# A change to a kernel

A Trainium2 kernel in raw Bass. Each change is traced through the code before it is run; then its result is given, and at the end why.

## The inputs

From the reference program:

~~~python
D_MODEL = 1024
BATCH = 1
SEQ = 1024
DEPTH = 1
DEC_BATCH = 8
DEC_SEQ = 1
PAST_LEN = 2048
PAGE_SIZE = 128
N_HEADS = 8
KV_HEADS = 2
HEADS_PER_GROUP = N_HEADS // KV_HEADS
HEAD_DIM = 64
Q_DIM = N_HEADS * HEAD_DIM
KV_DIM = KV_HEADS * HEAD_DIM
CMP_LEN = 32
CMP_STRIDE = 16
CMP_HID = 2 * HEAD_DIM
SEL_LEN = 64
N_SEL_BLOCKS = 16
WINDOW = 512
Q_BLOCK = 128
GM_GROUPS = 4
GM_CHUNK = 128
GM_DIM = D_MODEL // 2
GM_GROUP_DIM = GM_DIM // GM_GROUPS
D_FF = -(-8 * D_MODEL // (3 * 256)) * 256
PLE_DIM = 256
N_BUCKETS = 32
MAX_DISTANCE = 128
EPS = 1e-6
NEG_INF = -1e30
FORCE_SCORE = 1e6
IN_DIM = Q_DIM + 6 * KV_DIM + 3 * N_HEADS + 2 * GM_DIM + 2 * D_MODEL
kernel_name = 'nsa_gmlp_parallel_hybrid_step'
~~~

The reference program's inputs, by name, type and shape:

~~~text
x_prompt: float32 [1, 1024, 1024]
x_sample: float32 [8, 1, 1024]
cache_cmp_kv: float32 [1, 160, 128, 2, 2, 64]
cache_slc_kv: float32 [1, 160, 128, 2, 2, 64]
state_win_kv: float32 [1, 8, 512, 2, 2, 64]
page_table: int32 [8, 16]
p_prompt: float32 [1, 1, 1024, 256]
p_sample: float32 [1, 8, 1, 256]
rel_bias: float32 [32, 8]
ln_mix_pre: float32 [1, 1024]
w_in: float32 [1, 1024, 4376]
cmp_pe_k: float32 [1, 32, 64]
cmp_w1_k: float32 [1, 2048, 128]
cmp_w2_k: float32 [1, 128, 64]
cmp_pe_v: float32 [1, 32, 64]
cmp_w1_v: float32 [1, 2048, 128]
cmp_w2_v: float32 [1, 128, 64]
gm_ln_g: float32 [1, 512]
gm_ln_b: float32 [1, 512]
gm_ws: float32 [1, 4, 128, 128]
gm_bs: float32 [1, 4, 128]
w_branch_nsa: float32 [1, 512, 1024]
w_branch_gm: float32 [1, 512, 1024]
w_out: float32 [1, 1024, 1024]
ln_mix_post: float32 [1, 1024]
ln_ffn_pre: float32 [1, 1024]
w_ffn_gate: float32 [1, 1024, 2816]
w_ffn_up: float32 [1, 1024, 2816]
w_ffn_down: float32 [1, 2816, 1024]
ln_ffn_post: float32 [1, 1024]
w_ple: float32 [1, 256, 1024]
w_ple_gate: float32 [1, 1024, 1024]
ln_ple_post: float32 [1, 1024]
~~~

## The kernel

This version passes the check below. Parts that the changes do not touch are left out, as marked.

~~~python
import itertools
from contextlib import ExitStack
import concourse.bass as bass
from concourse import mybir
F32 = mybir.dt.float32
F32R = mybir.dt.float32r
I32 = mybir.dt.int32
ALU = mybir.AluOpType
ACT = mybir.ActivationFunctionType
AX = mybir.AxisListType.X
P = 128
D = 1024
T = 1024
B = 8
N = T + B
NT = 3
NW = N // NT
DC = D // P
TT = T // P
# ... lines 20 to 47 left out
class Stage:
# ... lines 49 to 53 left out
    def sems(self, names):
        new = [self.k.nc.alloc_semaphore(f"{self.name}_{n}") for n in names.split()]
        self.mine += new
        return new
    def psum(self, what, shape):
        return self.stack.enter_context(self.k.nc.psum_tensor(f"{self.name}_{what}", shape, F32))
# ... lines 60 to 64 left out
def build(nc, g, out, scratch, kept):
    with ExitStack() as ctx:
# ... lines 67 to 89 left out
        k.E = place("E", "E", [P, 5632])
# ... lines 91 to 95 left out
        k.R1 = sb("R1", [P, N])
        k.ident = sb("ident", [P, P])
        k.ones = sb("ones", [P, P])
# ... lines 99 to 126 left out
        k.MX = chunks(k.Z[:, 8 * N:16 * N], 8)
# ... lines 128 to 133 left out
        k.sq = chunks(k.E[:, 2 * N:4 * N], 2)
        k.ssq = k.E[:, 4 * N:5 * N]
# ... lines 136 to 151 left out
        flat = k.HL[:].rearrange("p c t -> p (c t)")
        k.w1h = flat[:, 0:4096].rearrange("p (kv c m) -> p kv c m", kv=2, c=16)
        k.TRL = flat[:, 4096:8192].rearrange("p (kv c x) -> p kv c x", kv=2, c=8)
        k.TRH = k.HH[:].rearrange("p c t -> p (c t)")[:, 4096:8192].rearrange("p (kv c x) -> p kv c x", kv=2, c=8)
        k.w1l = k.WS[:].rearrange("p a b c m -> p (a b c m)").rearrange("p (kv c m) -> p kv c m", kv=2, c=16)
        k.spilled, k.og_back, k.q_back = (ctx.enter_context(nc.semaphore(x)) for x in ("spilled", "og_back", "q_back"))
# ... lines 158 to 161 left out
        k.NB = k.E[:, 2304:4352].rearrange("p (h j) -> p h j", h=H)
        k.BC = k.E[:, 4352:5304].rearrange("p (h m) -> p h m", h=H)
# ... lines 164 to 169 left out
        project(k)
        compress(k)
        forget_semaphores(k)
        sample_attention(k)
        prompt_attention(k)
        forget_semaphores(k)
        merge(k)
        out_projection(k)
        ffn(k)
        ple(k)
        store_y(k)
def load_x(k):
    nc, g = k.nc, k.g
    with Stage(k, "load") as st:
        xtok = k.Z[:, 0:9 * D].rearrange("p (t f) -> p t f", f=D)
        ps = st.psum("ps", [P, 3, 1024])
        tb = st.psum("tb", [P, 2, 512])
        x_in = st.sems(" ".join(f"x_in_{t}" for t in range(9)))
        gains_turned, gains_out, near_in, repeated, row_done, row_out, pid_done, eye_in, const_in, ones_set, transposed, copied_even, copied_odd, rel_in, rel_sub, pid_in, pid_mul, squared = st.sems(
            "gains_turned gains_out near_in repeated row_done row_out pid_done eye_in const_in ones_set transposed copied_even copied_odd rel_in rel_sub pid_in pid_mul squared")
        SQ = [k.Hr[:, D * t:D * (t + 1)] for t in range(TT)] + [k.E[:, 0:D]]
# ... lines 191 to 195 left out
        spread = k.sel[0:16, 40:168].rearrange("p (i s) -> p i s", i=16)
# ... lines 197 to 203 left out
        def _(sp):
            sp.dma_start(k.ident[:], g["eye"]).then_inc(eye_in, 16)
            for t in range(TT):
# ... lines 207 to 209 left out
                if t == 3:
                    for i, n in enumerate(("ln_mix_pre", "ln_mix_post", "ln_ffn_pre", "ln_ffn_post", "ln_ple_post")):
# ... lines 212 to 217 left out
            sp.dma_start(k.scratch.rearrange("h n -> (h n)").rearrange("(a p x) -> p a x", p=P, x=384),
                         row.unsqueeze(1).to_broadcast([P, H, 384])).then_inc(k.rows_stored, 16)
# ... lines 220 to 222 left out
        def _(act):
            act.dma_start(k.relb[0:32, :], g["rel_bias"]).then_inc(rel_in, 16)
            act.dma_start(far, g["rel_bias"][31:32, :].to_broadcast([32, H])).then_inc(rel_in, 16)
# ... lines 226 to 228 left out
            for t in (0, 1, 2, 3, 4, 5, 8, 6, 7):
                m = P if t < TT else B
                act.wait_ge(x_in[t], 16)
                nc.scalar.activation(SQ[t][0:m], xtok[0:m, t, :], ACT.Square, accum_out=k.tiny[0:m, t:t + 1]).then_inc(squared, 1)
# ... lines 233 to 239 left out
        def _(pe):
            pe.wait_ge(eye_in, 16)
            for t in range(9):
# ... lines 243 to 250 left out
                if t == 1:
                    pe.wait_ge(pid_mul, 3)
                    nc.tensor.matmul(tb[:, 0, 0:B], spread, pages_f, start=True, stop=True).then_inc(pid_done, 1)
# ... lines 254 to 256 left out
                if t == 6:
                    pe.wait_ge(const_in, 80)
                    pe.wait_ge(pid_mul, 4)
                    nc.tensor.transpose(tb[:, 0, 16:56], rows, k.ident[0:40, 0:40]).then_inc(gains_turned, 1)
        @block.vector
        def _(dve):
            nc.vector.memset(k.ones[:], 1.0 / D).then_inc(ones_set, 1)
# ... lines 264 to 298 left out
class SquareSum:
    def __init__(self, k, st):
        self.k = k
        self.go, self.squared, self.summed = st.sems("ssq_go ssq_squared ssq_summed")
# ... lines 303 to 306 left out
    def square(self, act, chunk, m, s):
        act.wait_ge(self.summed, m + 1)
        act.sem_inc(self.go, 1)
        self.k.nc.scalar.activation(tokens(self.k.sq[:, s, :]), chunk, ACT.Square).then_inc(self.squared, 1)
# ... lines 311 to 315 left out
def norm_stage(k, name, src, residual=None, onto=None, spill=False, known=False):
    nc = k.nc
    with Stage(k, name) as st:
        ps = st.psum("ps", [P, NT, 512])
        squared, summed, mean, inverse, root, scaled, added_pool, added, spilled = st.sems(
            "squared summed mean inverse root scaled added_pool added spilled")
        sq, ssq = k.sq, k.ssq
# ... lines 323 to 342 left out
        def _(pe):
# ... lines 344 to 347 left out
            last.then_inc(mean, 1)
        @block.vector
        def _(dve):
            for c in range(0 if known else DC):
                dve.wait_ge(squared, c + 1)
                if c == 0:
                    nc.vector.tensor_copy(ssq, sq[:, 0, :]).then_inc(summed, 1)
                else:
                    dve.wait_ge(summed, c)
                    nc.vector.tensor_tensor(ssq, ssq, sq[:, c % 2, :], ALU.add).then_inc(summed, 1)
            dve.wait_ge(mean, 1)
            nc.vector.tensor_scalar(tokens(rstd), ps[:, :, 0:NW], EPS, None, ALU.add).then_inc(inverse, 1)
            dve.wait_ge(inverse, 1)
            nc.vector.reciprocal(rstd, rstd).then_inc(inverse, 1)
            dve.wait_ge(root, 1)
# ... lines 363 to 387 left out
class NormSplit:
    def __init__(self, k, st, gain, rstd):
        self.k, self.gain, self.rstd = k, gain, rstd
        self.scaled, self.hi_done, self.lo_done = st.sems("h_scaled h_hi h_lo")
        self.ring = chunks(k.E[:, 2 * N:5 * N], 3)
    def vector(self, dve):
        k, nc = self.k, self.k.nc
        def scale(c):
            if c >= 3:
                dve.wait_ge(self.lo_done, c - 2)
            nc.vector.scalar_tensor_tensor(out=self.ring[:, c % 3, :], in0=k.X[:, c, :], scalar=k.gains[:, self.gain, c:c + 1],
                                           in1=self.rstd, op0=ALU.mult, op1=ALU.mult).then_inc(self.scaled, 1)
        scale(0)
        scale(1)
        for c in range(DC):
            dve.wait_ge(self.hi_done, c + 1)
            nc.vector.tensor_tensor(k.HL[:, c, :], self.ring[:, c % 3, :], k.HH[:, c, :].bitcast(F32),
                                    ALU.subtract).then_inc(self.lo_done, 1)
            if c + 2 < DC:
                scale(c + 2)
    def scalar(self, act):
        for c in range(DC):
            act.wait_ge(self.scaled, c + 1)
            self.k.nc.scalar.activation(self.k.HH[:, c, :], self.ring[:, c % 3, :], ACT.Copy).then_inc(self.hi_done, 1)
class GainSplit:
    def __init__(self, k, st, gain, src):
        self.k, self.gain, self.src = k, gain, src
        self.hi_done, self.lo_done = st.sems("h_hi h_lo")
    def scalar(self, act, c):
        k = self.k
        k.nc.scalar.activation(k.HH[:, c, :], self.src[:, c, :], ACT.Copy, scale=k.gains[:, self.gain, c:c + 1]).then_inc(self.hi_done, 1)
    def vector(self, dve, c):
        k = self.k
        dve.wait_ge(self.hi_done, c + 1)
        k.nc.vector.scalar_tensor_tensor(out=k.HL[:, c, :], in0=self.src[:, c, :], scalar=k.gains[:, self.gain, c:c + 1],
                                         in1=k.HH[:, c, :].bitcast(F32), op0=ALU.mult, op1=ALU.subtract).then_inc(self.lo_done, 1)
def weight(ap, at, cols=P):
    return ap[:, bass.ds(at, cols)].rearrange("(c p) m -> p c m", p=P)
def row_sums(k, ps, sq, first=True, last=True):
    for t in range(9):
        m = P if t < TT else B
        x = k.nc.tensor.matmul(ps[0:m, t:t + 1], sq[:, t * P:t * P + m], k.ones[:, 0:1], start=first, stop=last)
    return x
# ... lines 431 to 437 stand in the diff
        self.k = k
        self.rs = k.tiny[:, 0:9]
        self.cleared, self.mean, self.inverse, self.rooted = st.sems(" ".join(f"{name}_{x}" for x in ("cleared", "mean", "inverse", "rooted")))
    def clear(self, dve):
        self.k.nc.vector.memset(self.rs[:, TT:TT + 1], 1.0).then_inc(self.cleared, 1)
    def vector(self, dve, ps):
        nc = self.k.nc
        dve.wait_ge(self.cleared, 1)
        dve.wait_ge(self.mean, 1)
        nc.vector.tensor_scalar(self.rs[:, 0:TT], ps[:, 0:TT], EPS, None, ALU.add).then_inc(self.inverse, 1)
        nc.vector.tensor_scalar(self.rs[0:B, TT:TT + 1], ps[0:B, TT:TT + 1], EPS, None, ALU.add).then_inc(self.inverse, 1)
        dve.wait_ge(self.inverse, 2)
        nc.vector.reciprocal(self.rs, self.rs).then_inc(self.inverse, 1)
    def scalar(self, act):
        act.wait_ge(self.inverse, 3)
        self.k.nc.scalar.activation(self.rs, self.rs, ACT.Sqrt).then_inc(self.rooted, 1)
def gemm_tile(k, acc, s, src, nk):
    for c in range(nk):
        for n in range(NT):
            last = k.nc.tensor.matmul(acc[:, s, n, 0:NW], k.W[:, s, c, :], src[:, c, n * NW:(n + 1) * NW],
                                      start=(c == 0), stop=(c == nk - 1))
    return last
def split_tile(k, acc, s, ws, hi, lo, nk, first=0, more=False, wait=None):
    for c in range(first, nk):
        if wait is not None:
            wait[0].wait_ge(wait[1], c + 1)
        for part, src in ((0, hi), (0, lo), (1, hi)):
            for n in range(NT):
                last = k.nc.tensor.matmul(acc[:, s, n, 0:NW], k.WS[:, ws, part, c, :], src[:, c, n * NW:(n + 1) * NW],
                                          start=(c == 0 and part == 0 and src is hi), stop=(c == nk - 1 and part == 1 and not more))
    return last
def split_weights(k, pool, s, ws, nk, hi_done, count, split_done):
    w = k.W[:, s, 0:nk, :]
    k.nc.gpsimd.tensor_copy(k.WS[:, ws, 0, 0:nk, :], w).then_inc(hi_done, 1)
    pool.wait_ge(hi_done, count + 1)
    k.nc.gpsimd.tensor_tensor(k.WS[:, ws, 1, 0:nk, :], w, k.WS[:, ws, 0, 0:nk, :].bitcast(F32),
                              ALU.subtract).then_inc(split_done, 1)
def project(k):
    nc, g, out, w = k.nc, k.g, k.out, k.g["w_in"]
    NG = 4
    with Stage(k, "proj") as st:
        acc = st.psum("acc", [P, 2, NT, 512])
        tp = st.psum("tp", [P, 2, 512])
        mm_done, acc_free, acted, tr_done, tp_free, hi_done, split_done, split_half, inverse, rooted, spilled, samples_copied = st.sems(
            "mm_done acc_free acted tr_done tp_free hi_done split_done split_half inverse rooted spilled samples_copied")
        gm_in, w_turned, w_masked, stats, norm, v_ready, biased, gated, smp_t, smp, v_stored = st.sems(
            "gm_in w_turned w_masked stats norm v_ready biased gated smp_t smp v_stored")
        h = GainSplit(k, st, 0, k.XA)
        rs = k.tiny[:, 0:9]
        tmp_kv = chunks(k.E[:, 0:2 * N], 2)
        tmp_v = chunks(k.ONr[:, 0:2 * N], 2)
        mix = k.ONr[:, 0:2048].rearrange("p (b t) -> p b t", b=2)
# ... lines 490 to 519 left out
        def _(sp):
            sp.dma_start(k.kept, k.Z[:, 13104:21360]).then_inc(spilled, 16)
            for j, (kind, i) in enumerate(tiles):
# ... lines 523 to 525 left out
                sp.wait_ge(split_done, j - 1)
# ... lines 527 to 532 left out
                if j == 6:
                    sp.wait_ge(spilled, 16)
                    sp.wait_ge(h.lo_done, DC)
                    sp.dma_start(gb, g["gm_ln_g"].to_broadcast([P, GM])).then_inc(gm_in, 16)
                    sp.dma_start(bb, g["gm_ln_b"].to_broadcast([P, GM])).then_inc(gm_in, 16)
# ... lines 538 to 557 left out
            sp.wait_ge(mm_done, at["gm", 3] + 1)
# ... lines 559 to 562 left out
            sp.wait_ge(mm_done, at["q", 2] + 1)
            sp.dma_start(k.w1[:, 1], g["cmp_w1_v"].rearrange("(c p) m -> p c m", p=P)).then_inc(k.w1_in, 16)
            sp.wait_ge(mm_done, at["q", 3] + 1)
# ... lines 566 to 569 left out
        def _(pool):
            pool.wait_ge(k.wfull[0], base[0] + full[0])
            for b in range(2):
                c = slice(4 * b, 4 * b + 4)
                nc.gpsimd.tensor_copy(k.WS[:, 0, 0, c, :], k.W[:, 0, c, :]).then_inc(hi_done, 1)
                pool.wait_ge(hi_done, b + 1)
                nc.gpsimd.tensor_tensor(k.WS[:, 0, 1, c, :], k.W[:, 0, c, :], k.WS[:, 0, 0, c, :].bitcast(F32),
                                        ALU.subtract).then_inc(split_half if b == 0 else split_done, 1)
            for j in range(1, len(tiles)):
                x = j % 2
                pool.wait_ge(k.wfull[x], base[x] + full[j])
                if j >= 2:
                    pool.wait_ge(mm_done, at[tiles[j - 2]] + 1)
                split_weights(k, pool, x, x, DC, hi_done, j + 1, split_done)
# ... lines 584 to 587 left out
        def _(pe):
            def turn(x):
# ... lines 590 to 594 left out
                pe.wait_ge(acc_free, at[x] + 1)
                for q in range(3):
                    pe.wait_ge(tp_free, n + q - 1)
                    bank = (n + q) % 2
                    if q < 2:
                        for t in range(4):
                            last = nc.tensor.transpose(tp[:, bank, t * P:t * P + m], tmp[0:m, (4 * q + t) * P:(4 * q + t + 1) * P],
                                                       k.ident[0:m, 0:m])
                    else:
                        last = nc.tensor.transpose(tp[0:B, bank, 0:m], tmp[0:m, T:N], k.ident[0:m, 0:m])
                    last.then_inc(tr_done, 1)
            def spread():
                pe.wait_ge(rooted, 1)
                for q in range(3):
                    if q == 2:
# ... lines 610 to 620 stand in the diff
                if kind == "gm":
                    if i == 0:
                        pe.wait_ge(v_ready, 1)
                        pe.wait_ge(w_masked, 1)
                    pe.wait_ge(acc_free, u - 1)
                    flat = acc[:, u % 2].rearrange("p n w -> p (n w)")
                    for t in range(TT):
                        last = nc.tensor.matmul(flat[:, t * P:(t + 1) * P], k.vtok[:, t, i * P:(i + 1) * P], wT[:, i, :],
                                                start=True, stop=True)
                    last.then_inc(mm_done, 1)
                    if i == 0:
                        for q in range(NG):
                            last = nc.tensor.transpose(tp[:, 1, q * B:(q + 1) * B], k.vtok[0:B, TT, q * P:(q + 1) * P],
                                                       k.ident[0:B, 0:B])
# ... lines 635 to 637 left out
                if u >= 2:
                    pe.wait_ge(acc_free, u - 1)
                if j == 0:
                    pe.wait_ge(split_half, 1)
                    split_tile(k, acc, 0, 0, k.HH, k.HL, 4, more=True, wait=(pe, h.lo_done))
                    pe.wait_ge(split_done, 1)
                    split_tile(k, acc, 0, 0, k.HH, k.HL, DC, first=4, wait=(pe, h.lo_done)).then_inc(mm_done, 1)
                    spread()
                    continue
                pe.wait_ge(split_done, j + 1)
                split_tile(k, acc, u % 2, j % 2, k.HH, k.HL, DC).then_inc(mm_done, 1)
# ... lines 649 to 657 left out
        def _(act):
            def copy(x):
                n = 3 + 3 * turned.index(x)
                kind, i = x
                for q in range(3):
# ... lines 663 to 666 left out
                    if kind == "gate":
                        if q < 2:
                            nc.scalar.activation(k.gtok[:, t, :], four[:, :, 0:24], ACT.Copy).then_inc(tp_free, 1)
                        else:
                            nc.scalar.activation(k.gfm[:], tmp_kv[0:24, 0, T:N], ACT.Copy).then_inc(tp_free, 1)
                    else:
                        to = k.kvtok if kind == "kv" else k.vtok
                        f = slice(i * P, (i + 1) * P)
                        if q < 2:
                            nc.scalar.activation(to[:, t, f], four, ACT.Copy).then_inc(tp_free, 1)
                        else:
                            nc.scalar.activation(to[0:B, TT, f], src[0:B, 0:P], ACT.Copy).then_inc(tp_free, 1)
# ... lines 679 to 681 left out
            nc.scalar.activation(rs, rs, ACT.Sqrt).then_inc(rooted, 1)
            for c in range(4, DC):
                h.scalar(act, c)
            for q in range(3):
                act.wait_ge(tr_done, q + 1)
                a, n = (512 * q, 512) if q < 2 else (T, B)
                nc.scalar.activation(k.R1[:, a:a + n], tp[:, q % 2, 0:n], ACT.Copy).then_inc(tp_free, 1)
            for u, x in enumerate(users):
# ... lines 690 to 692 left out
                if x in acts:
                    act.wait_ge(acc_free, u + 1)
# ... lines 695 to 707 left out
        def _(dve):
# ... lines 709 to 726 left out
            def mixed(u):
# ... lines 728 to 800 left out
def prompt_rows(k):
# ... lines 802 to 804 left out
    for i, n in enumerate("kv"):
        to = k.E[:, 2048 * i:2048 * (i + 1)].rearrange("p (s r d) -> p s r d", s=2, r=16)
# ... lines 807 to 810 left out
def compress(k):
    nc, g = k.nc, k.g
    with Stage(k, "cmp") as st:
        tp = st.psum("tp", [P, 4, 512])
        pre = st.psum("pre", [P, 2, 512])
# ... lines 816 to 1008 left out
def sample_attention(k):
    nc, g = k.nc, k.g
    R = B * H
    with Stage(k, "smp") as st:
        tp = st.psum("tp", [P, 2, 512])
# ... lines 1014 to 1016 left out
        nb_in, cmp_set, bc_set, edge, keys_hi, keys_lo, keys_lo1, before_in, cleared, placed, qs_placed, q_ready, wide, gate_rows, gp_turned, group_out, scored_cmp, negated, exped_cmp, inverted_cmp, scaled, turned_cmp, turned_out, imp1, imp1_out, imp, imp_out, ranked, spread, mask_out, gates_done, gates_out, new_done, new_out = st.sems(
            "nb_in cmp_set bc_set edge keys_hi keys_lo keys_lo1 before_in cleared placed qs_placed q_ready wide gate_rows gp_turned group_out scored_cmp negated exped_cmp inverted_cmp scaled turned_cmp turned_out "
            "imp1 imp1_out imp imp_out ranked spread mask_out gates_done gates_out new_done new_out")
        win_done, turned, act_copied, dve_copied, self_done, scored, minimum, win_min, exped, selves, totals, pv_done, o_part, o_turned, o_done, zeroed = st.sems(
# ... lines 1021 to 1052 left out
        before = on[1][0:R, 592:856]
# ... lines 1054 to 1302 left out
        def _(dve):
# ... lines 1304 to 1367 left out
            def attention_constants():
# ... lines 1369 to 1377 left out
                first = k.gtok[:, 0, :].rearrange("p (h r) -> p h r", r=3)[:, :, 0]
# ... lines 1379 to 1441 left out
def prompt_attention(k):
    nc = k.nc
    S = 8 * TT
    with Stage(k, "att") as st:
        sS = st.psum("slc", [P, 1024])
        sW = st.psum("win", [P, 1024])
        tp = st.psum("tp", [P, 3, 512])
        op = st.psum("op", [P, 512])
        q_hi, q_ready, scored_s, scored_w, biased, neg_s, neg_w, exp_s, exp_w, factor_s, factor_w, p_ready, pt_done, act_copied, dve_copied, pv_done, o_copied, cleared, x_back = st.sems(
# ... lines 1451 to 1453 left out
        flat = [xr[:, 4128:5920], k.Hr[:, 3584:5376], k.Hr[:, 5376:7168]]
# ... lines 1455 to 1732 left out
def merge(k):
    nc, g, w = k.nc, k.g, k.g["w_in"]
    with Stage(k, "merge") as st:
        acc = st.psum("acc", [P, 2, NT, 512])
        gates_done, branch_done, scaled, sig, gated, merged, hi_done, split_half, split_done, bw_hi, bw_done, b_hi, b_lo = st.sems(
# ... lines 1738 to 1791 left out
        def _(pool):
            pool.wait_ge(k.first_in, 32)
            for b in range(2):
                c = slice(4 * b, 4 * b + 4)
                nc.gpsimd.tensor_copy(k.WS[:, 0, 0, c, :], first_gate[:, c, :]).then_inc(hi_done, 1)
                pool.wait_ge(hi_done, b + 1)
                nc.gpsimd.tensor_tensor(k.WS[:, 0, 1, c, :], first_gate[:, c, :], k.WS[:, 0, 0, c, :].bitcast(F32),
                                        ALU.subtract).then_inc(split_half if b == 0 else split_done, 1)
# ... lines 1800 to 1833 left out
        def _(dve):
# ... lines 1835 to 1843 left out
            for u, (j, m) in enumerate(tiles):
# ... lines 1845 to 1847 left out
                nc.vector.tensor_tensor(tokens(SA[:, u % 2, :]), acc[:, 0, :, 0:NW], tokens(k.R1[:]), ALU.mult).then_inc(scaled, 1)
# ... lines 1849 to 1852 left out
                if j == 1:
                    nc.vector.tensor_tensor(tokens(k.MT[:, m, :]), tokens(SA[:, u % 2, :]), acc[:, 1, :, 0:NW], ALU.mult).then_inc(gated, 1)
                else:
                    if m >= 2:
                        dve.wait_ge(merged, m - 1)
                    nc.vector.tensor_tensor(tokens(TM[:, u % 2, :]), tokens(SA[:, u % 2, :]), acc[:, 1, :, 0:NW], ALU.mult).then_inc(gated, 1)
                    dve.wait_ge(gated, u + 1)
                    nc.vector.tensor_tensor(k.MT[:, m, :], k.MT[:, m, :], TM[:, u % 2, :], ALU.add).then_inc(merged, 1)
            dve.wait_ge(merged, 8)
def one(ap, m):
    return tokens(ap[:, bass.ds(m, 1), :].rearrange("p a t -> p (a t)"))
# ... lines 1864 to 1872 stand in the diff
        k.wcount[1] += 5 * 16
        block = st.block()
        @block.sync
        def _(sp):
            for m in range(1, 8):
                if m >= 3:
                    sp.wait_ge(split_done, m - 2)
                sp.dma_start(k.W[:, m % 2, :, :], weight(g["w_out"], m * P)).then_inc(k.wfull[m % 2], 16)
                if m == 2:
                    sp.wait_ge(m_lo, DC)
                    sp.dma_start(k.Z[:, 0:DC * N], k.kept).then_inc(x_back, 16)
            sp.wait_ge(split_done, 6)
            sp.dma_start(k.W[:, 0, :, :], weight(g["w_ffn_gate"], 0)).then_inc(k.wfull[0], 16)
            sp.wait_ge(split_done, 7)
            sp.dma_start(k.W[:, 1, :, :], weight(g["w_ffn_up"], 0)).then_inc(k.wfull[1], 16)
            sp.wait_ge(x_back, 16)
        @block.gpsimd
        def _(pool):
            for m in range(1, 9):
                pool.wait_ge(k.wfull[m % 2], base[m % 2] + 16 * ((m + 1) // 2 if m % 2 else m // 2))
                if m >= 2:
                    pool.wait_ge(mm_done, m - 1)
                split_weights(k, pool, m % 2, m % 2, DC, hi_done, m - 1, split_done)
        @block.tensor
        def _(pe):
            for m in range(8):
                if m:
                    pe.wait_ge(split_done, m)
# ... lines 1901 to 1924 stand in the diff
    return ap[:, at + 4 * r:at + 4 * r + 4, h * HN:(h + 1) * HN]
def two(ap):
    return ap.rearrange("p (n w) -> p n w", n=2)
def ffn(k):
    nc, g = k.nc, k.g
    with Stage(k, "ffn") as st:
        acc = st.psum("acc", [P, 8, 512])
        gate_done, up_done, silu_done, gated, scaled, rescaled, spread, mixed, x_new, squared2, summed2, r_copied, spilled, zeroed = st.sems(
            "gate_done up_done silu_done gated scaled rescaled spread mixed x_new squared2 summed2 r_copied spilled zeroed")
        h_hi, h_lo, c_hi, c_split, eaten, scaled_x, t_sum, t_hi, b_hi, built, stored, x_back = st.sems(
            "h_hi h_lo c_hi c_split eaten scaled_x t_sum t_hi b_hi built stored x_back")
        w_hi, w_lo, w_sum, product, copied, taken, d_hi, d_split, half_done, acc_free, a_hi, a_lo, slot_ok = st.sems(
            "w_hi w_lo w_sum product copied taken d_hi d_split half_done acc_free a_hi a_lo slot_ok")
# ... lines 1938 to 1944 stand in the diff
        for s in range(2):
            k.wcount[s] += (FIRST - 1) * 16
        gate_w, up_w, down_w = g["w_ffn_gate"], g["w_ffn_up"], g["w_ffn_down"]
        SL, GU = k.E[:, 0:N], k.E[:, N:2 * N]
# ... lines 1949 to 1956 stand in the diff
        slot = [acc[:, b:b + 2, 0:QN] for b in BANK]
        zf, zr, hf, hh, hl = k.Zf, k.ZR, k.Hf, k.HH, k.HL
        b11, b21, b22 = quarter(zf, 0, 0), quarter(zf, 1, 0), quarter(zf, 1, 1)
# ... lines 1960 to 2113 left out
        def _(pe):
# ... lines 2115 to 2125 left out
            def block_product(v, j):
                b = BANK[j]
                pe.wait_ge(w_lo, 7 * v + (j + 1))
                for c in range(4):
                    for part, src in ((0, highs[j]), (0, lows[j]), (1, highs[j])):
                        for h in range(2):
                            last = nc.tensor.matmul(acc[:, b + h, 0:QN], k.WR[:, RING[j], part, c, :], src[:, c, h * QN:(h + 1) * QN],
                                                    start=(c == 0 and part == 0 and src is highs[j]), stop=(c == 3 and part == 1))
# ... lines 2134 to 2149 left out
            def down(p, s, chunk_wait=None, eat=()):
                for x in range(DK):
# ... lines 2152 to 2157 left out
                    for q, (part, src) in enumerate(((0, hi), (0, lo), (1, hi))):
                        for n in range(NT):
                            last = nc.tensor.matmul(side[s][:, n], k.WS[:, f, part, c, :], src[:, n * NW:(n + 1) * NW],
                                                    start=(x == 0 and q == 0), stop=(x == DK - 1 and q == 2))
                    if c == HALVES[f] - 1:
# ... lines 2163 to 2178 stand in the diff
                    if c == DC - 1:
                        last.then_inc(gate_done, 1)
                pe.wait_ge(squared2, c + 1)
                row_sums(k, mean[1], k.sq[:, c % 2, :], first=False, last=False).then_inc(summed2, 1)
# ... lines 2183 to 2190 stand in the diff
            chunk(1, 5)
            pe.wait_ge(roots[1].rooted, 1)
# ... lines 2193 to 2206 stand in the diff
                pe.wait_ge(c_split, 2 * u + 1)
                pe.wait_ge(gated, u)
                for c in range(DC):
                    last = chunk(1, c)
# ... lines 2211 to 2236 left out
            with pe.Fori(1, 3) as i:
                for s in range(2):
                    pe.wait_ge(acc_free, 2 * i + (s - 1))
                    down(0, s, (4 * i + (2 * s + 1), 4 * i + (2 * s + 2)))
            pe.wait_ge(acc_free, 5)
            down(0, 0, (13, 14))
            pe.wait_ge(acc_free, 6)
            down(0, 1, (15, 16), eat=range(DK))
            pe.wait_ge(acc_free, 7)
            down(1, 0, (17, 18, DK))
            pe.wait_ge(acc_free, 8)
            down(1, 1, (19, 20))
            with pe.Fori(1, 3) as i:
                for s in range(2):
                    pe.wait_ge(acc_free, 2 * i + (8 + s - 1))
                    down(1, s, (4 * i + (16 + 2 * s + 1), 4 * i + (16 + 2 * s + 2)))
            pe.wait_ge(acc_free, 13)
            down(1, 0, (29, 30))
            pe.wait_ge(acc_free, 14)
            down(1, 1, (31, 32), eat=(0, 1))
        @block.scalar
        def _(act):
            def high(v, j):
# ... lines 2260 to 2264 left out
                nc.scalar.activation(k.WR[:, RING[j], 0], S3 if a is None else k.WQ[:, a], ACT.Copy).then_inc(w_hi, 1)
# ... lines 2266 to 2273 left out
            def unit(v, last=False):
# ... lines 2275 to 2303 left out
                high(v + 1, 0)
                silu(v, (taken, 7 * v + 4))
                act.wait_ge(product, 7 * v + 6)
                high(v + 1, 1)
# ... lines 2308 to 2317 stand in the diff
                    w = slice(n * NW, (n + 1) * NW) if c == 0 else slice(0, N)
                    act.wait_ge(x_new, n + 1 if c == 0 else c + NT)
                    nc.scalar.activation(hh[:, c, w], k.MT[:, c, w], ACT.Copy, scale=gain[:, c:c + 1]).then_inc(h_hi, 1)
                if c >= 2:
                    act.wait_ge(summed2, c - 1)
# ... lines 2323 to 2329 stand in the diff
            store(0)
            silu(1, (scaled, 2))
            for i, (src, to) in enumerate(((T3, T3h), (T1, T1h), (T2, T2h))):
                act.wait_ge(t_sum, i + 1)
                nc.scalar.activation(to, src, ACT.Copy).then_inc(t_hi, 1)
# ... lines 2335 to 2353 left out
            for m in range(8):
                wait_tile(act, m)
                nc.scalar.activation(tokens(k.F[:, m, :]), side[m % 2], ACT.Copy).then_inc(acc_free, 1)
# ... lines 2357 to 2367 left out
            for m in range(8):
                act.wait_ge(acc_free, 8 + m + 1)
                squares.square(act, tokens(k.F[:, m, :]), m, m % 2)
        @block.vector
        def _(dve):
# ... lines 2373 to 2412 left out
                    for x in range(7, DK):
                        lo(0, x)
            def scale(u):
# ... lines 2416 to 2422 stand in the diff
                nc.vector.tensor_tensor(SL, SL, k.R1[:], ALU.mult).then_inc(rescaled, 1)
            def gate(u):
                dve.wait_ge(rescaled, u + 1)
# ... lines 2426 to 2429 left out
            def t_low(i, to, src, hi):
                dve.wait_ge(t_hi, i)
                nc.vector.tensor_tensor(to, src, hi.bitcast(F32), ALU.subtract).then_inc(built, 1)
            def b_low(i, to, src, hi):
                dve.wait_ge(b_hi, i)
                nc.vector.tensor_tensor(to, src, hi.bitcast(F32), ALU.subtract).then_inc(built, 1)
            def t_difference(i, to, a, b):
                if i:
# ... lines 2438 to 2453 stand in the diff
                i, w = (c + NT, slice(0, N)) if n is None else (n + 1, slice(n * NW, (n + 1) * NW))
# ... lines 2455 to 2467 stand in the diff
            for c in range(2, DC):
                mix(c)
                residual(c)
                low(c - 1)
            low(DC - 1)
            roots[1].clear(dve)
            roots[1].vector(dve, mean[1])
            scale(0)
            def scaled_chunk(c):
                x = k.MT[:, c, :]
                for w, r in ((slice(0, T), flat2), (slice(T, N), k.R1[:, T:N])):
                    nc.vector.scalar_tensor_tensor(out=x[:, w], in0=x[:, w], scalar=pre[:, c:c + 1], in1=r, op0=ALU.mult,
# ... lines 2480 to 2513 left out
            for m in range(8):
                wait_tile(dve, 8 + m)
                nc.vector.tensor_tensor(tokens(k.F[:, m, :]), tokens(k.F[:, m, :]), side[m % 2], ALU.add).then_inc(acc_free, 1)
# ... lines 2517 to 2519 left out
            dve.wait_ge(squares.summed, DC + 2)
def ple(k):
    nc, g = k.nc, k.g
    with Stage(k, "ple") as st:
        acc = st.psum("acc", [P, 2, NT, 512])
        tp = st.psum("tp", [P, 2, 512])
        p_in, e_in, tr_done, tr_copied, gate_done, e_done, e_copied, sig, gated, hi_done, split_done, spread, r_copied, mixed, x_new, x_hi, x_lo, scaled = st.sems(
# ... lines 2527 to 2531 left out
        squares = SquareSum(k, st)
        root = RowRoot(k, st, "post")
        flat = acc[:, 1].rearrange("p n w -> p (n w)")[:, 0:N]
# ... lines 2535 to 2539 left out
        def _(sp):
# ... lines 2541 to 2543 left out
            for m in range(8):
                if m >= 2:
                    sp.wait_ge(split_done, m - 1)
                sp.dma_start(k.W[:, m % 2, 0:8, :], weight(g["w_ple_gate"], m * P)).then_inc(k.wfull[m % 2], 16)
        @block.tensor
        def _(pe):
            row_sums(k, acc[:, 0, 0, 0:9], k.ssq).then_inc(root.mean, 1)
# ... lines 2551 to 2651 left out
def store_y(k):
    nc = k.nc
    with Stage(k, "store") as st:
        ps = st.psum("ps", [P, 2, 2, 1024])
        turned, scaled, summed, stores = st.sems("turned scaled summed stores")
        root = RowRoot(k, st, "root")
        yt = k.Z[:, 0:9 * D].rearrange("p (t f) -> p t f", f=D)
        mean = ps[:, 1, 1, 0:9]
# ... lines 2660 to 2763 left out
    data = {n: _np.ascontiguousarray(inputs[n]).reshape(s) for n, s in _VIEWS.items()}
# ... lines 2765 to 2775 left out
~~~

## The check

Each version is built for the chip and then run in the instruction-level simulator with its race detector on. The run must end, and the outputs must be finite and agree with the reference within bounds. A version can fail by a data race, a semaphore race, a deadlock, NaN or inf, wrong values, a read of memory that it has not written, or a refusal by the build. The simulator fills memory that was never written with NaN and refuses most reads of bytes that still belong to an earlier tile.

## Change 1, to the kernel above

~~~diff
--- before.py
+++ after.py
@@ -431,7 +431,7 @@
 def row_spread(k, flat, rs):
     for t in range(9):
         m = P if t < TT else B
-        x = k.nc.tensor.matmul(flat[:, t * P:t * P + m], rs[0:m, t:t + 1].to_broadcast([m, P]), k.ident[0:m, 0:m], start=True, stop=True)
+        x = k.nc.tensor.transpose(flat[:, t * P:t * P + m], rs[0:m, t:t + 1].to_broadcast([m, P]), k.ident[0:m, 0:m])
     return x
 class RowRoot:
     def __init__(self, k, st, name):
@@ -610,11 +610,10 @@
                         pe.wait_ge(tp_free, 1)
                     if q < 2:
                         for t in range(4):
-                            last = nc.tensor.matmul(tp[:, q, t * P:(t + 1) * P], rs[:, 4 * q + t:4 * q + t + 1].to_broadcast([P, P]),
-                                                    k.ident[:], start=True, stop=True)
+                            last = nc.tensor.transpose(tp[:, q, t * P:(t + 1) * P], rs[:, 4 * q + t:4 * q + t + 1].to_broadcast([P, P]),
+                                                       k.ident[:])
                     else:
-                        last = nc.tensor.matmul(tp[:, 0, 0:B], rs[0:B, TT:TT + 1].to_broadcast([B, P]), k.ident[0:B, 0:B],
-                                                start=True, stop=True)
+                        last = nc.tensor.transpose(tp[:, 0, 0:B], rs[0:B, TT:TT + 1].to_broadcast([B, P]), k.ident[0:B, 0:B])
                     last.then_inc(tr_done, 1)
             for u, x in enumerate(users):
                 kind, i = x
@@ -1864,9 +1863,13 @@
 def out_projection(k):
     nc, g = k.nc, k.g
     with Stage(k, "out") as st:
-        acc = st.psum("acc", [P, 2, NT, 512])
-        mm_done, acc_free, hi_done, split_done, m_hi, m_lo, x_back = st.sems(
-            "mm_done acc_free hi_done split_done m_hi m_lo x_back")
+        banks = st.psum("acc", [P, 8, 512])
+        acc = banks[:, 0:6].rearrange("p (s n) w -> p s n w", s=2)
+        mean, flat, flat_s = banks[:, 7, 0:9], banks[:, 6:8].rearrange("p n w -> p (n w)"), banks[:, 2, NW:NW + B]
+        zeros = k.E[:, 5400:5409]
+        root = RowRoot(k, st, "mix")
+        mm_done, acc_free, hi_done, split_done, m_hi, m_lo, x_back, zeroed, squared7, spread = st.sems(
+            "mm_done acc_free hi_done split_done m_hi m_lo x_back zeroed squared7 spread")
         squares = SquareSum(k, st)
         base = list(k.wcount)
         k.wcount[0] += 4 * 16
@@ -1901,24 +1904,51 @@
                 if m >= 2:
                     pe.wait_ge(acc_free, m - 1)
                 split_tile(k, acc, m % 2, m % 2, k.HH, k.HL, DC, wait=(pe, m_lo) if m == 0 else None).then_inc(mm_done, 1)
+            pe.wait_ge(zeroed, 1)
+            nc.tensor.matmul(mean, k.ident[:], zeros, start=True, stop=False)
+            pe.wait_ge(squares.summed, 9)
+            row_sums(k, mean, k.ssq, first=False, last=False)
+            for n, (a, b) in enumerate(((0, 2), (2, 5), (5, 9))):
+                pe.wait_ge(squared7, n + 1)
+                for t in range(a, b):
+                    m = P if t < TT else B
+                    nc.tensor.matmul(mean[0:m, t:t + 1], k.sq[:, 1, t * P:t * P + m], k.ones[:, 0:1], start=False, stop=False)
+            nc.tensor.matmul(mean, k.ident[:], zeros, start=False, stop=True).then_inc(root.mean, 1)
+            pe.wait_ge(acc_free, 7)
+            pe.wait_ge(root.rooted, 1)
+            for t in range(9):
+                m = P if t < TT else B
+                to = flat[:, t * P:t * P + m] if t < TT else flat_s
+                last = nc.tensor.transpose(to, root.rs[0:m, t:t + 1].to_broadcast([m, P]), k.ident[0:m, 0:m])
+            last.then_inc(spread, 1)
         @block.scalar
         def _(act):
             for c in range(DC):
                 nc.scalar.activation(k.HH[:, c, :], k.MT[:, c, :], ACT.Copy).then_inc(m_hi, 1)
             for m in range(8):
                 act.wait_ge(mm_done, m + 1)
-                squares.square(act, acc[:, m % 2, :, 0:NW], m, m % 2)
+                if m < 7:
+                    squares.square(act, acc[:, m % 2, :, 0:NW], m, m % 2)
+                else:
+                    act.wait_ge(squares.summed, 8)
+                    for n in range(NT):
+                        nc.scalar.activation(k.sq[:, 1, n * NW:(n + 1) * NW], acc[:, 1, n, 0:NW], ACT.Square).then_inc(squared7, 1)
                 nc.scalar.activation(tokens(k.MX[:, m, :]), acc[:, m % 2, :, 0:NW], ACT.Copy).then_inc(acc_free, 1)
+            root.scalar(act)
             act.wait_ge(acc_free, 8)
         @block.vector
         def _(dve):
             for c in range(DC):
                 dve.wait_ge(m_hi, c + 1)
                 nc.vector.tensor_tensor(k.HL[:, c, :], k.MT[:, c, :], k.HH[:, c, :].bitcast(F32), ALU.subtract).then_inc(m_lo, 1)
+            nc.vector.memset(zeros, 0.0).then_inc(zeroed, 1)
             squares.start(dve)
-            for m in range(8):
+            for m in range(7):
                 squares.add(dve, m, m % 2)
-            dve.wait_ge(squares.summed, DC + 2)
+            root.clear(dve)
+            root.vector(dve, mean)
+            dve.wait_ge(root.rooted, 1)
+            dve.wait_ge(spread, 1)
 RING = (0, 1, 2, 3, 0, 1, 2)
 BANK = (0, 2, 4, 6, 0, 2, 6)
 def quarter(ap, r, h, at=0):
@@ -1938,7 +1968,7 @@
         w_in = st.sems("w_in_11 w_in_12 w_in_21 w_in_22")
         d_in = st.sems("d_in_0 d_in_1")
         raw_in = st.sems("raw_first raw_rest raw_staged raw_17 raw_18 raw_19 raw_20 raw_21")
-        roots = [RowRoot(k, st, "mix"), RowRoot(k, st, "pre")]
+        roots = [None, RowRoot(k, st, "pre")]
         squares = SquareSum(k, st)
         done = (gate_done, up_done)
         base = list(k.wcount)
@@ -1949,8 +1979,7 @@
         p1, u2, u3 = (k.E[:, 2 * N + i * HN:2 * N + (i + 1) * HN] for i in range(3))
         S3 = k.E[:, 4 * N:4 * N + 512].rearrange("p (c m) -> p c m", c=4)
         zeros = k.E[:, 5400:5409]
-        mean = [acc[:, 6, 0:9], acc[:, 7, 0:9]]
-        flat = acc[:, 3:6].rearrange("p n w -> p (n w)")[:, 0:N]
+        mean = [None, acc[:, 7, 0:9]]
         flat2 = acc[:, 6:8].rearrange("p n w -> p (n w)")
         flat2s = acc[:, 2, NW:NW + B]
         side = [acc[:, 3 * s:3 * s + 3, 0:NW] for s in range(2)]
@@ -2163,16 +2192,14 @@
                         last.then_inc(half_done, 1)
                     elif x in eat:
                         last.then_inc(eaten, 1)
-            row_sums(k, mean[0], k.ssq).then_inc(roots[0].mean, 1)
-            pe.wait_ge(roots[0].rooted, 1)
-            row_spread(k, flat, roots[0].rs).then_inc(spread, 1)
-            pe.wait_ge(zeroed, 1)
-            nc.tensor.matmul(mean[1], k.ident[:], zeros, start=True, stop=False)
             late = 4
             for c in range(DC):
                 if c == 0:
                     for n in range(NT):
                         third(n)
+                    pe.wait_ge(zeroed, 1)
+                    pe.wait_ge(r_copied, 2)
+                    nc.tensor.matmul(mean[1], k.ident[:], zeros, start=True, stop=False)
                 else:
                     pe.wait_ge(h_lo, c + NT)
                     last = chunk(0, c)
@@ -2183,8 +2210,6 @@
                 if c >= late:
                     if c == late:
                         pe.wait_ge(c_split, 1)
-                        pe.wait_ge(r_copied, 1)
-                        pe.wait_ge(mixed, NT)
                     chunk(1, c - late)
             nc.tensor.matmul(mean[1], k.ident[:], zeros, start=False, stop=True).then_inc(roots[1].mean, 1)
             chunk(1, 4)
@@ -2193,14 +2218,14 @@
             for t in range(9):
                 m = P if t < TT else B
                 to = flat2[:, t * P:t * P + m] if t < TT else flat2s
-                last = nc.tensor.matmul(to, roots[1].rs[0:m, t:t + 1].to_broadcast([m, P]), k.ident[0:m, 0:m], start=True, stop=True)
+                last = nc.tensor.transpose(to, roots[1].rs[0:m, t:t + 1].to_broadcast([m, P]), k.ident[0:m, 0:m])
             last.then_inc(spread, 1)
             chunk(1, 6)
             chunk(1, 7).then_inc(up_done, 1)
             for u in range(1, FIRST):
                 pe.wait_ge(c_split, 2 * u)
                 pe.wait_ge(scaled, u)
-                pe.wait_ge(r_copied, 3)
+                pe.wait_ge(r_copied, 4)
                 for c in range(DC):
                     last = chunk(0, c)
                 last.then_inc(gate_done, 1)
@@ -2308,10 +2333,9 @@
                 act.wait_ge(product, 7 * v + 7)
                 high(v + 1, 2)
                 high(v + 1, 3)
-            roots[0].scalar(act)
-            act.wait_ge(spread, 1)
-            act.wait_ge(mixed, NT)
-            nc.scalar.activation(k.R1[:], flat, ACT.Copy).then_inc(r_copied, 1)
+            act.wait_ge(mixed, NT + 1)
+            nc.scalar.activation(k.R1[:, 0:T], flat2, ACT.Copy).then_inc(r_copied, 1)
+            nc.scalar.activation(k.R1[:, T:N], flat2s, ACT.Copy).then_inc(r_copied, 1)
             gain = k.gains[:, 2, :]
             for c in range(DC):
                 for n in range(NT) if c == 0 else (None,):
@@ -2323,7 +2347,7 @@
                 nc.scalar.activation(k.sq[:, c % 2, :], k.MT[:, c, :], ACT.Square).then_inc(squared2, 1)
             act.dma_start(k.kept, k.Z[:, 0:DC * N]).then_inc(spilled, 16)
             roots[1].scalar(act)
-            act.wait_ge(spread, 2)
+            act.wait_ge(spread, 1)
             nc.scalar.activation(k.R1[:, T:N], flat2s, ACT.Copy).then_inc(r_copied, 1)
             nc.scalar.activation(k.R1[:, 0:T], flat2, ACT.Copy).then_inc(r_copied, 1)
             silu(0, (scaled, 1))
@@ -2416,7 +2440,7 @@
                 dve.wait_ge(gate_done, u + 1)
                 if u:
                     dve.wait_ge(gated, u)
-                dve.wait_ge(r_copied, 3)
+                dve.wait_ge(r_copied, 4)
                 nc.vector.tensor_tensor(tokens(SL), side[0], tokens(k.R1[:]), ALU.mult).then_inc(scaled, 1)
             def rescale(u):
                 dve.wait_ge(silu_done, u + 1)
@@ -2438,16 +2462,17 @@
                     dve.wait_ge(t_sum, i)
                 nc.vector.tensor_tensor(to, a, b, ALU.subtract).then_inc(t_sum, 1)
             nc.vector.memset(zeros, 0.0).then_inc(zeroed, 1)
-            roots[0].clear(dve)
-            roots[0].vector(dve, mean[0])
-            dve.wait_ge(spread, 1)
             post, pre = k.gains[:, 1, :], k.gains[:, 2, :]
             def mix(c, n=None):
-                w = slice(0, N) if n is None else slice(n * NW, (n + 1) * NW)
-                nc.vector.scalar_tensor_tensor(out=k.MX[:, c, w], in0=k.MX[:, c, w], scalar=post[:, c:c + 1], in1=(k.R1 if c else flat)[:, w],
+                w = slice(0, N) if n is None else slice(n * NW, min((n + 1) * NW, T))
+                if n == NT:
+                    nc.vector.scalar_tensor_tensor(out=k.MX[:, 0, T:N], in0=k.MX[:, 0, T:N], scalar=post[:, 0:1], in1=flat2s,
+                                                   op0=ALU.mult, op1=ALU.mult).then_inc(mixed, 1)
+                    return
+                nc.vector.scalar_tensor_tensor(out=k.MX[:, c, w], in0=k.MX[:, c, w], scalar=post[:, c:c + 1], in1=(k.R1 if c else flat2)[:, w],
                                                op0=ALU.mult, op1=ALU.mult).then_inc(mixed, 1)
             def residual(c, n=None):
-                i, w = (c + NT, slice(0, N)) if n is None else (n + 1, slice(n * NW, (n + 1) * NW))
+                i, w = (c + NT + 1, slice(0, N)) if n is None else (n + 1 + n // 2, slice(n * NW, (n + 1) * NW))
                 dve.wait_ge(mixed, i)
                 nc.vector.tensor_tensor(k.MT[:, c, w], k.MT[:, c, w], k.MX[:, c, w], ALU.add).then_inc(x_new, 1)
             def low(c, n=None):
@@ -2455,13 +2480,13 @@
                 dve.wait_ge(h_hi, i)
                 nc.vector.scalar_tensor_tensor(out=hl[:, c, w], in0=k.MT[:, c, w], scalar=pre[:, c:c + 1], in1=hh[:, c, w].bitcast(F32),
                                                op0=ALU.mult, op1=ALU.subtract).then_inc(h_lo, 1)
-            for n in range(NT):
+            for n in range(NT + 1):
                 mix(0, n)
             for n in range(NT):
                 residual(0, n)
             low(0, 0)
             low(0, 1)
-            dve.wait_ge(r_copied, 1)
+            dve.wait_ge(r_copied, 2)
             mix(1)
             low(0, 2)
             residual(1)
~~~

### Trace

1. The hunks in order.
   - `row_spread`: matmul against `k.ident` becomes `transpose`, same operands.
   - `project`'s `spread`: the same swap, on `tp` banks and `rs`.
   - `out_projection` head: `acc` becomes a view of `banks` [P,8,512]. New names are `mean`, `flat`, `flat_s`, `zeros`, `root`, `zeroed`, `squared7`, `spread`.
   - `out_projection` body: PE sums the rows and spreads the root; ACT squares tile 7 in thirds; DVE adds 7 tiles, then runs the root.
   - `ffn` head: `roots[0]`, `mean[0]` and `flat` go.
   - `ffn` PE: the first mean and spread go, the zeroing matmul moves into c == 0, two waits at `late` go, the spread uses `transpose`, `r_copied` 3 becomes 4.
   - `ffn` ACT: R1 is copied from `flat2` and `flat2s` in two pieces; `spread` 2 becomes 1.
   - `ffn` DVE: `mix` gains a fourth piece, and the counts in `residual` and `r_copied` shift.

2. Is the swapped instruction the same product? The old form is `rs` broadcast [m,P] as lhsT and `k.ident[0:m, 0:m]` as rhs, giving [P,m]. The Trainium skill's TensorE page gives a transpose as `in.T @ identity`, with the data as one operand. For t = 0 the shapes are [128,128] to [128,128]; for t = 8, [8,128] to [128,8]. All operands are fp32, so the paired 2-byte write rule does not apply. In `project`, `tp[:, q, t * P:(t + 1) * P]` stays inside one bank. The values match the old ones.

3. Bank layout in `out_projection`. NW = 1032/3 = 344. `acc` s = 0 is banks 0-2 and s = 1 is banks 3-5. `flat` is banks 6-7, `mean` is bank 7 columns 0:9, and `flat_s` is bank 2 columns 344:352, beyond the 344 columns a tile uses. The total is 8 banks, exactly the PSUM.

4. Do the square counts still fit? `start` and `add` are left out, but the old end wait `DC + 2` after eight adds, and `square`'s wait `summed >= m + 1`, fit two increments from the start and one per add. Add m then ends at m + 3. Seven adds give 9, which is PE's `pe.wait_ge(squares.summed, 9)`. Tile 7 uses slot 1, last read by add 5, which ends at 8; `act.wait_ge(squares.summed, 8)` covers that overwrite. Add 6 reads slot 0 and is not disturbed.

5. The thirds of tile 7. `squared7` 1 means columns 0:344; t = 0,1 read 0:256. Value 2 means 0:688; t = 2..4 read up to 640. Value 3 means 0:1032; t = 5..8 read up to 1032. Each wait covers its reads. ACT reads banks 3-5 here while PE writes bank 7, so there is no collision.

6. Accumulation in `mean`. `zeros` is memset by DVE with `zeroed`, and PE waits for it. The opening matmul has start=True on all 128 partitions and 9 columns; everything after has start=False. No other group opens in bank 7 before the closing matmul, so the bits remain set. Tile 7's squares go straight in, the other seven through `k.ssq`, and `k.ones` holds 1/D, so the mean is complete. E[5400:5409] lies beyond `ssq`, which ends at 5N = 5160, and beyond both `sq` slots.

7. Can `flat` overwrite `mean` too soon? DVE reads `mean` after `root.mean`, ACT takes the root after `inverse` 3, and PE writes bank 7 for t = 4..7 after `root.rooted`. That chain orders the overwrite.
   For `flat_s` in bank 2, the last tile there is m = 6. Its copy makes `acc_free` 7, and PE waits for 7. The square of tile 6 was read by add 6, already waited for through `summed` 9. No ACT access to bank 2 remains.

8. Waiting cycles in `out_projection`. ACT's `root.scalar` needs DVE's three `inverse` increments, which need `mean`. PE's `mean` needs `summed` 9 and `squared7` 3, both supplied before those waits. DVE's last waits are `rooted` and `spread`; PE supplies the latter after `acc_free` 7. No cycle is present. Dropping `summed` 10 goes with dropping the eighth add.

9. Across the stages: `ffn` reads `flat2 = acc[:, 6:8]` and `flat2s = acc[:, 2, NW:NW + B]` with no write of its own first. Both stages allocate [P,8,512], the full PSUM, so the same indices name the same bytes: banks 6-7, and bank 2 at 344:352. DVE waits for `spread` before its block ends. The code of `Stage` that joins engines is left out. The bytes are written, so no NaN fill is met. Whether a check objects to a read through a new tensor name is not shown; the Trainium skill's PSUM page says data persists physically.

10. `mix` in pieces. n = 0: 0:344, n = 1: 344:688, n = 2: 688:min(1032,1024) = 688:1024, n = 3: 1024:1032 from `flat2s`. `mixed` reaches 4. `residual(0, n)` waits n + 1 + n//2: 1, 2, 4. The third piece includes 1024:1032, so 4 is needed and given. For c = 1, `mix(1)` makes 5 and the wait is 1 + 4 = 5; for c = 7 it is 11 against 11. `x_new` still counts 3 + c, matching ACT's `c + NT`.

11. Do ACT and DVE collide on banks 6-7 or 2? ACT waits `mixed` 4 before reading `flat2`, so all four DVE reads are finished. From c = 1 DVE reads R1, after `r_copied` 2. Good for both banks.

12. Does PE write bank 2 under those reads? `third`'s body is left out; the later `h_lo` wait of c + NT, 4 for c = 1, suits three increments for the thirds. The DVE order is `low(0, 0)`, `low(0, 1)`, then `dve.wait_ge(r_copied, 2)`, `mix(1)`, `low(0, 2)`. If third 2 waits for the third increment, it follows both R1 copies. Thirds 0 and 1 are in banks 0 and 1, untouched by the readers. The opening of `mean[1]` in bank 7 has its own `r_copied` 2 wait, and its `zeros` wait moved with it.

13. Removed waits at `late`. They kept `chunk(1, ...)`, banks 3-5, off the old `flat` in banks 3-5. Nothing is read there now at this point, so nothing needs them.

14. Later counts. `r_copied` now goes 1, 2, then 3 and 4 after the second root. DVE's `scale(0)` waits 4 before `scaled_chunk` is defined or called, so R1[T:N] and `flat2` are settled for it. `spread` is incremented once in `ffn`, and ACT waits for 1. Any wait on `mixed`, `spread` or `r_copied` in the omitted lines cannot be checked.

15. Second spread in `ffn`: its transposes write bank 7 after `roots[1].rooted`, and `flat2s` in bank 2 follows the finished gate tile on PE. R1's overwrite by ACT comes after the last mix: `roots[1].scalar` depends on DVE's root, issued after every `residual`, which waited for `mixed` 11.

16. Weighing: every printed count and bank agrees. The riskiest new access is the `ffn` read of PSUM written in the previous stage; equal full-size allocations and `dve.wait_ge(spread, 1)` close it as far as the lines show. For bank 2, `dve.wait_ge(r_copied, 2)` before `low(0, 2)` closes the collision. The remaining doubt is the omitted waits and a check on the renamed tensor. The forecast is a pass.

Verdict before the run: it passes the check (chance of passing: 75 in 100).

### Result

The version read memory that it had not written, or went out of bounds.

~~~text
RuntimeError: Attempt to read data for psum tensor ffn_acc (id: 17) accessed memory that's potentially conflicting with
  - out_acc (line 59, 
~~~

## Trying a fix

The message names the read tensor, `ffn_acc` (id 17), and a conflicting one, `out_acc`, whose "line 59" is the return line of `Stage.psum`; it is cut after that. In `out_projection` the change's nine transposes write `flat` (banks 6-7) and `flat_s` (bank 2, columns 344:352) through `out_acc`. `ffn` allocates `ffn_acc` over the same banks, and its first `mix` pieces read `flat2` and `flat2s` before PE writes them there. Steps 9 and 16 relied on equal addresses, but those bytes still belong to the earlier tensor. The repair tried here gives writer and readers one live PSUM tensor. Allocating it in `build` around both stages covers the DVE reads and both ACT copies to R1, and keeps the early spread. No other printed stage reads an earlier stage's PSUM.

~~~diff
--- before.py
+++ after.py
@@ -175,6 +175,8 @@
         forget_semaphores(k)
         merge(k)
-        out_projection(k)
-        ffn(k)
+        with nc.psum_tensor("out_ffn_acc", [P, 8, 512], F32) as banks:
+            k.banks = banks
+            out_projection(k)
+            ffn(k)
         ple(k)
         store_y(k)
@@ -1864,5 +1866,5 @@
     nc, g = k.nc, k.g
     with Stage(k, "out") as st:
-        banks = st.psum("acc", [P, 8, 512])
+        banks = k.banks
         acc = banks[:, 0:6].rearrange("p (s n) w -> p s n w", s=2)
         mean, flat, flat_s = banks[:, 7, 0:9], banks[:, 6:8].rearrange("p n w -> p (n w)"), banks[:, 2, NW:NW + B]
@@ -1959,5 +1961,5 @@
     nc, g = k.nc, k.g
     with Stage(k, "ffn") as st:
-        acc = st.psum("acc", [P, 8, 512])
+        acc = k.banks
         gate_done, up_done, silu_done, gated, scaled, rescaled, spread, mixed, x_new, squared2, summed2, r_copied, spilled, zeroed = st.sems(
             "gate_done up_done silu_done gated scaled rescaled spread mixed x_new squared2 summed2 r_copied spilled zeroed")
~~~

Both stages now index one [P, 8, 512] tensor, so `flat2` and `flat2s` are bytes that tensor wrote. Its eight banks are all of PSUM; `merge` releases its own before the allocation, and `ple` allocates after the release. No semaphore count moves. The risk left is a second fault behind this one: an omitted wait on `mixed` or `r_copied`, or a dependence across stages that the new tensor identity exposes. A pass is more likely than not. Chance of passing: 82 in 100.

The patched version passed the check.

The run confirms that one tensor open across both stages ends the refused read and that no second fault follows; the patched version was not run on a chip. The views keep the same banks and columns, so the printed program does the same work at the same places: the patch changes only which tensor owns the bytes. It meets the simulator's ownership rule and so quiets the check; it does not mend a fault that a chip would likely meet. It adds no wait. It gives up none of the change, and the printed instructions and semaphore counts stay as they were. The forecast's "`merge` releases its own before the allocation" rests on the left-out exit of `Stage`.

## Why change 1 failed

The deciding rule is stated in the check: the simulator refuses most reads of bytes that still belong to an earlier tile. Before the change, `ffn` ran `row_spread(k, flat, roots[0].rs)` into its own `acc` before `mix` read it. On a chip the values would likely survive, since the Trainium skill's PSUM page says data persists physically, both tensors fill all 8 banks, and DVE waits for `spread`.

The trace in hindsight. Step 9 went wrong. It found the exact place, then closed it with "the same indices name the same bytes" and said that an objection to the new name "is not shown". The check's own text gives the rule, and the printed `psum` method, with `self.stack.enter_context` and `f"{self.name}_{what}"`, points to two tensors with separate lives. Persistence on the chip was taken to answer a rule of the simulator.

Step 16 repeated this: it ranked the access riskiest, yet closed it with equal allocations and `dve.wait_ge(spread, 1)`, which orders the accesses but does not extend the first tensor's life.

Steps 4 to 8 and 10, on counts and banks, agree with the printed code on recount. Step 12 rests partly on the unprinted `third`, as it says. The patched version passed with all those counts unchanged.

To carry over. When a change moves a PSUM result's producer into an earlier stage, check that producer and reader use one tensor still open at the read; equal addresses and a wait do not satisfy this simulator's ownership check.
